# A change to a kernel

A Trainium2 kernel in raw Bass. Each change is traced through the code before it is run; then its result is given, and at the end why.

## The inputs

From the reference program:

~~~python
D_MODEL = 1024
BATCH = 1
SEQ = 256
DEPTH = 1
D_MIX = D_MODEL
ATTN_HEAD_DIM = 64
ATTN_HEADS = (D_MIX // 2) // ATTN_HEAD_DIM
ATTN_KV_HEADS = 2
ATTN_WIDTH = ATTN_HEADS * ATTN_HEAD_DIM
ATTN_KV_WIDTH = ATTN_KV_HEADS * ATTN_HEAD_DIM
WINDOW = 128
BLOCK = 128
ROPE_THETA = 10000.0
GLA_HEADS = 4
GLA_WIDTH = D_MIX - ATTN_WIDTH
GLA_DV = GLA_WIDTH // GLA_HEADS
GLA_DK = GLA_DV // 2
GLA_QK_WIDTH = GLA_HEADS * GLA_DK
GLA_GATE_RANK = 16
GLA_GATE_TAU = 16.0
GLA_CHUNK = 64
D_FF = 2816
PLE_DIM = 256
EPS = 1e-6
IN_SIZES = (ATTN_WIDTH, ATTN_KV_WIDTH, ATTN_KV_WIDTH,
            GLA_QK_WIDTH, GLA_QK_WIDTH, GLA_WIDTH, GLA_GATE_RANK, GLA_WIDTH)
D_IN = sum(IN_SIZES)
DEPTH_2 = 2
N_AB_LAYERS = (DEPTH_2 + 1) // 2
N_C_LAYERS = DEPTH_2 // 2
M_HEADS = 4
M_QK_DIM = 64
M_V_DIM = 128
M_CHUNK = 64
GATE_SOFTCAP = 15.0
G_HEADS = 4
G_K_DIM = 128
G_V_DIM = 128
G_CHUNK = 64
SHORT_CONV = 4
C_HEADS = 8
C_K_DIM = D_MODEL // C_HEADS
C_V_DIM = D_MODEL // C_HEADS
C_CHUNK = 32
def setup_inputs(seed=0):
    out = dict(first_inputs(seed))
    for name, value in second_inputs(seed + 1).items():
        if name != "x":
            out[name + "_2"] = value
    return out
def setup_inputs(seed=0):
    import zlib
    import numpy as np
    out = dict(_drawn_inputs(seed))
    spreads = {}
    factors = {'q_norm': 6.104,
     'k_norm': 5.215,
     'attn_sinks': 31.34,
     'ple_gate_norm': 3.801,
     'ffn_conv_b_2': 2.739}
    for name, (base, spread) in spreads.items():
        noise = np.random.default_rng([zlib.crc32(name.encode()), seed]).standard_normal(out[name].shape)
        drawn = base * np.exp(spread * noise) if base else spread * noise
        out[name] = __import__('jax').numpy.asarray(drawn.astype(out[name].dtype))
    for name, factor in factors.items():
        out[name] = (out[name] * factor).astype(out[name].dtype)
    return out
~~~

## The kernel

This version passes the check below. Parts that the changes do not touch are left out, as marked.

~~~python
from contextlib import ExitStack
import numpy as np
import concourse.bass as bass
from concourse import mybir
F32 = mybir.dt.float32
F32R = mybir.dt.float32r
U32 = mybir.dt.uint32
ALU = mybir.AluOpType
ACT = mybir.ActivationFunctionType
AX_X = mybir.AxisListType.X
P = 128
SEQ = 256
NT = SEQ // P
D = 1024
KC = D // P
# ... lines 16 to 19 left out
BANK = 512
# ... lines 21 to 62 left out
    def after(self, name):
        if self.numbered is None:
            return self.sem("pe_done"), 1
        s, n = self.numbered[name]
        return self.sem(s), n
def build(nc, A, out, numbered, stop=None):
    const_at, _ = shape_constants()
    ctx = ExitStack()
    with ctx:
        steps = Steps(nc, ctx, numbered)
        after = steps.after
        def sb(name, shape, dt=F32):
            return ctx.enter_context(nc.sbuf_tensor(name, shape, dt))
        def sem(name):
            return ctx.enter_context(nc.semaphore(name))
# ... lines 78 to 80 left out
        xh = sb("xh", [P, KC, SEQ], F32R)
        xl = sb("xl", [P, KC, SEQ], F32R)
# ... lines 83 to 87 left out
        small = sb("small", [P, 1792])
        zero_r = sb("zero_r", [P, P], F32R)
        arena = sb("arena", [P, 13824])
        psum = ctx.enter_context(nc.psum_tensor("psum", [P, 8, BANK], F32))
# ... lines 92 to 100 left out
        def bank(b, a=0, n=BANK):
            return psum[:, b, a:a + n]
# ... lines 103 to 108 left out
        nrm = arena[:, 11776:13824].rearrange("p (t d) -> p t d", t=NT)
# ... lines 110 to 114 left out
        lo_done = sem("lo_done")
        used = sem("used")
# ... lines 117 to 141 left out
        def pool_gain(pool, name):
# ... lines 143 to 146 left out
            for v in GAINS[n][1]:
                pool.dma_start(gain[:, n % 2, at:at + v.shape[0]], v.partition_broadcast(P)).then_inc(gains_in[n % 2], 16)
# ... lines 149 to 161 left out
        first_slot, total_slots = {}, 0
        for part, slots in PARTS:
            first_slot[part] = total_slots
            total_slots += slots
        def sp_slot(sp, s, i, shape, parts):
            if not (isinstance(i, int) and s + RING * i < RING):
                sp.wait_ge(lo_done, 2 * (s - RING) + 2 + 2 * RING * i)
# ... lines 169 to 198 left out
        def split_hi(act, p, shape=(4, 512), i=0):
            if p % 2 == 0:
                act.wait_ge(loaded[(p // 2) % RING], 32 * (p // 2 // RING + 1) + 32 * i)
            if not (isinstance(i, int) and p + 2 * RING * i < RING):
                act.wait_ge(used, p - RING + 1 + 2 * RING * i)
            r, hi, _ = piece_of(p, shape)
            nc.scalar.activation(hi, r, ACT.Copy).then_inc(hi_done, 1)
        def split_lo(dve, p, shape=(4, 512), i=0):
            dve.wait_ge(hi_done, p + 1 + 2 * RING * i)
            r, hi, lo = piece_of(p, shape)
            nc.vector.tensor_tensor(lo, r, hi.bitcast(F32), ALU.subtract).then_inc(lo_done, 1)
        def weights(p, a, b):
            return (whi[:, p % RING, 0:a * b].rearrange("p (a b) -> p a b", a=a),
                    wlo[:, p % RING, 0:a * b].rearrange("p (a b) -> p a b", a=a))
        def three(pe_out, sh, sl, mh, ml, start, stop):
            nc.tensor.matmul(pe_out, sh, mh, start=start, stop=False, skip_group_check=True)
            nc.tensor.matmul(pe_out, sh, ml, start=False, stop=False, skip_group_check=True)
            return nc.tensor.matmul(pe_out, sl, mh, start=False, stop=stop, skip_group_check=True)
        def pe_turn(pe, X, t, b, to, tile, ready):
            pe.wait_ge(*after(ready))
            for c in range(4):
                last = nc.tensor.transpose(bank(to, c * P, P), tile[:, t, b * BANK + c * P:b * BANK + c * P + P], ident)
            last.then_inc(*steps.did("pe", f"{X}.T{t}{b}"))
        def turned(t, b, at):
            return (bank(at).rearrange("p (c t) -> p c t", c=4),
                    xh[:, 4 * b:4 * b + 4, t * P:t * P + P], xl[:, 4 * b:4 * b + 4, t * P:t * P + P])
        def act_turn(act, X, t, b, at):
            src, hi, _ = turned(t, b, at)
            act.wait_ge(*after(f"{X}.T{t}{b}"))
            nc.scalar.activation(hi, src, ACT.Copy).then_inc(*steps.did("act", f"{X}.xh{t}{b}"))
        def dve_turn(dve, X, t, b, at):
            src, hi, lo = turned(t, b, at)
            dve.wait_ge(*after(f"{X}.xh{t}{b}"))
            nc.vector.tensor_tensor(lo, src, hi.bitcast(F32), ALU.subtract).then_inc(*steps.did("dve", f"{X}.xl{t}{b}"))
        half_power = few.take(64)
        junk, junk2 = few.take(1), few.take(1)
        def pool_rstd(pool, name, total, n, count, scratch):
            nc.gpsimd.tensor_scalar(scratch, total, 1.0 / count, EPS, ALU.mult, ALU.add)\
                .then_inc(*steps.did("pool", f"{name}.mean"))
            pool.wait_ge(*after(f"{name}.mean"))
# ... lines 239 to 241 left out
        POST = {"abo": "abp", "ffn2": "ffn2p", "hgo": "hgp", "ffn3": "ffn3p"}
        BANKS = [(t, b) for t in range(NT) for b in range(2)]
        sums = {}
        def row_sums(X):
            if X not in sums:
                sums[X] = (few.take(4), few.take(NT), few.take(NT))
            return sums[X]
        def cut(tile, t, b):
            return tile[:, t, b * BANK:b * BANK + BANK]
        def product_ready(prev, t, b):
            if (t, b) == (1, 1):
                return used, 2 * (first_slot[prev] + dict(PARTS)[prev])
            return after(f"{prev}.acc{t}{b}")
        def act_squares(act, src, total, t, b, done):
# ... lines 256 to 270 stand in the diff
                for b in range(2):
                    wait_h(act, prev, t, b)
                    act_squares(act, cut(h, t, b), total, t, b, f"{X}.ss{t}{b}")
            def scale(t, b):
                act.wait_ge(*after(f"{X}.r{t}"))
                act.wait_ge(*after(f"{X}.w{t}{b}"))
# ... lines 277 to 287 stand in the diff
                act_turn(act, X, 1, b, 2 + b)
        def wait_h(eng, prev, t, b):
            if prev == "x":
                if b == 0:
                    eng.wait_ge(x_in[t], 16)
# ... lines 293 to 303 stand in the diff
                        .then_inc(*steps.did("pool", f"{Y_}.{ss}m{t}"))
                    pool.wait_ge(*after(f"{Y_}.{ss}{t}1"))
                    pool.wait_ge(*after(f"{Y_}.{ss}m{t}"))
                    nc.gpsimd.tensor_scalar(m, total[:, 2 * t + 1:2 * t + 2], 1.0 / D, m, ALU.mult, ALU.add)\
                        .then_inc(*steps.did("pool", f"{Y_}.{ss}n{t}"))
                    pool.wait_ge(*after(f"{Y_}.{ss}n{t}"))
                    nc.gpsimd.tensor_tensor(r[:, t:t + 1], m, half_power[:, 0:1], ALU.pow)\
                        .then_inc(*steps.did("pool", f"{Y_}.{'pr' if ss == 'ps' else 'r'}{t}"))
        def dve_between(dve, prev, X):
            def product_gain(t, b):
                g = gain_of(dve, POST[prev])
                dve.wait_ge(*after(f"{prev}.ps{t}{b}"))
                nc.vector.tensor_tensor(cut(nrm, t, b), bank(2 * t + b), g[:, b * BANK:b * BANK + BANK], ALU.mult)\
                    .then_inc(*steps.did("dve", f"{prev}.p{t}{b}"))
            def gated(t, b):
                dve.wait_ge(*after(f"ple.g{t}{b}"))
                nc.vector.tensor_tensor(cut(sgm, t, b), cut(sgm, t, b), cut(emb, t, b), ALU.mult).then_inc(*steps.did("dve", f"ple.m{t}{b}"))
# ... lines 321 to 326 left out
            def add(t):
                for b in range(2):
# ... lines 329 to 336 left out
                    elif prev == "ple":
                        dve.wait_ge(*after(f"ple.m{t}{b}"))
# ... lines 339 to 342 left out
            def gained(t, b):
                g = gain_of(dve, X)
                dve.wait_ge(*after(f"{X}.ss{t}{b}"))
# ... lines 346 to 353 left out
            if prev == "x":
# ... lines 355 to 358 left out
                for t, b in BANKS:
                    dve_turn(dve, X, t, b, 2 * t + b)
                return
            if prev in POST or prev == "ple":
                prepare(1)
# ... lines 364 to 387 stand in the diff
                for n, (hi, lo) in enumerate(parts):
                    if (t, b) == (0, 0):
                        pe.wait_ge(lo_done, p + n + 1)
                    wh, wl = weights(p + n, 1, D)
                    last = three(bank(2 * t + b), hi[:, tok], lo[:, tok], wh[:, 0, col], wl[:, 0, col],
                                 start=(start and n == 0), stop=(n == len(parts) - 1))
                    if (t, b) == (1, 1):
# ... lines 395 to 436 stand in the diff
                    kc = 2 * k + kk
# ... lines 438 to 447 stand in the diff
                pe_piece(pe, p + c, hidh[:, q, c, :], hidl[:, q, c, :], False, i)
        def ffn_loop(eng, body):
            body(0)
            with eng.Fori(1, GROUPS // 2) as i:
# ... lines 452 to 460 stand in the diff
                for half in range(2):
                    q = p + 4 + 6 * half
                    pe_gate_up(pe, n, i * 2 + half + 1, (half + 1) % 2, q, i)
# ... lines 464 to 470 left out
        def act_hidden(act, n, g, q, p, i):
            G0 = n * GROUPS
            first = isinstance(g, int) and g == 0
            act.wait_ge(used, p + 2 * RING * i - (0 if first else 2))
            if n < 2:
                nc.scalar.activation(sg[:, q], psum[:, 4 + 2 * q:6 + 2 * q, 0:256], ACT.Silu).then_inc(sg_ready, 1)
# ... lines 477 to 508 left out
        def act_hid_hi(act, n, g, q, p, i):
            act.wait_ge(hp_ready, g + n * GROUPS + 1)
            if not (isinstance(g, int) and g < 2):
                act.wait_ge(used, p - 6 + 2 * RING * i)
# ... lines 513 to 539 left out
        def dve_ffn(dve, n, following):
# ... lines 541 to 557 left out
            first_pieces(split_lo, dve, following, (0, 1))
            dve_hid_lo(dve, n, g, 0)
            if n == 1:
                dve_turn_p(dve)
            first_pieces(split_lo, dve, following, (2, 3))
        def rows(a):
            return a.rearrange("p (b n) -> p b n", b=2)
        def first_pieces(split, eng, st, which):
            for k in which if st in stages else ():
                if st in ("ple", "ab"):
                    first, shape = (2 * first_slot["emb"], (2, D)) if st == "ple" else (2 * first_slot["ab"], (8, 16))
                    split(eng, first + k, shape if k < 2 else (4, 512) if st == "ab" else (2, D))
                else:
                    split(eng, 2 * first_slot[st] + k)
        ALL = slice(None)
# ... lines 573 to 606 left out
        def piece_at(part, u):
            return 2 * (first_slot[part] + 2 * u)
# ... lines 609 to 616 left out
        eT = arena[:, 0:3072].rearrange("p (s k n) -> p s k n", s=3, k=8)
        a_ss, a_r = few.take(20), few.take(20)
# ... lines 619 to 628 stand in the diff
            pe_unit(pe, piece_at(X, 2), columns=[(0, bank(5, 0, 256), True), (128, bank(5, 256, 256), False)],
                    rows=[(256, 272, [bank(6, 0, 16), bank(6, 16, 16)], (True, False))], shape=(4, 272))
        def act_a_rows(act):
            act.wait_ge(used, piece_at("mix0", 2))
            sq = sqa.rearrange("p (t n) -> p t n", t=NT)
            nc.scalar.activation(sq[:, :, 0:512], psum[:, 0:2, :], ACT.Square).then_inc(*steps.did("act", "a.sq"))
            nc.scalar.activation(sq[:, :, 512:640], psum[:, 2:4, 0:128], ACT.Square).then_inc(*steps.did("act", "a.sk"))
            nc.scalar.activation(av, psum[:, 2:4, 128:256], ACT.Copy).then_inc(*steps.did("act", "a.v"))
        def pool_a(pool):
            pool.wait_ge(*after("a.ss"))
            pool_rstd(pool, "a.r", a_ss, 20, 64, a_r)
        def dve_a_sums(dve):
            sq = sqa.rearrange("p (t n) -> p t n", t=NT)
            ss = a_ss.rearrange("p (t k) -> p t k", t=NT)
            dve.wait_ge(*after("a.sk"))
            nc.vector.tensor_reduce(ss, sq.rearrange("p t (k d) -> p t k d", d=64), AX_X, ALU.add)\
                .then_inc(*steps.did("dve", "a.ss"))
        def dve_a_rows(dve):
# ... lines 647 to 663 left out
            for name, n, out_, heads in (("k", kn, kr, 2), ("q", qn, qr, 8)):
# ... lines 665 to 668 left out
                lo, hi = slice(0, 32), slice(32, 64)
                dve.wait_ge(*after(f"a.{name}g"))
                nc.vector.tensor_tensor(o[:, :, :, lo], v[:, :, :, lo], c, ALU.mult).then_inc(*steps.did("dve", f"a.{name}1"))
                nc.vector.tensor_tensor(o[:, :, :, hi], v[:, :, :, hi], c, ALU.mult).then_inc(*steps.did("dve", f"a.{name}2"))
                if name == "q":
                    dve.wait_ge(*after("a.kr"))
                nc.vector.tensor_tensor(t_, v[:, :, :, hi], s, ALU.mult).then_inc(*steps.did("dve", f"a.{name}3"))
                dve.wait_ge(*after(f"a.{name}3"))
                nc.vector.tensor_tensor(o[:, :, :, lo], o[:, :, :, lo], t_, ALU.subtract).then_inc(*steps.did("dve", f"a.{name}4"))
                dve.wait_ge(*after(f"a.{name}4"))
                nc.vector.tensor_tensor(t_, v[:, :, :, lo], s, ALU.mult).then_inc(*steps.did("dve", f"a.{name}5"))
                dve.wait_ge(*after(f"a.{name}5"))
                nc.vector.tensor_tensor(o[:, :, :, hi], o[:, :, :, hi], t_, ALU.add).then_inc(*steps.did("dve", f"a.{name}r"))
# ... lines 682 to 697 left out
        def act_a_turned(act):
            act.wait_ge(*after("a.T"))
            nc.scalar.activation(rows(qT), psum[:, 0:2, :], ACT.Copy).then_inc(*steps.did("act", "a.qT"))
# ... lines 701 to 704 left out
        def pe_a_scores(pe):
            for name in ("a.qT", "a.kT", "g.q", "g.k", "g.glr"):
                pe.wait_ge(*after(name))
            for par in range(2):
                part = slice(64 * par, 64 * par + 64)
# ... lines 710 to 852 left out
        def dve_g_sum(dve):
# ... lines 854 to 856 left out
            for c in range(2):
                part = slice(c * 256, c * 256 + 256)
# ... lines 859 to 872 left out
        def dve_level_l(dve, X, n, half, q, k, e, l, ready=()):
# ... lines 874 to 887 left out
        def pe_g_levels(pe):
            for t in range(NT):
                pe_turn(pe, "mix0o", t, 0, t, mix, "a.mix1")
            for n in range(len(ALL_LEVELS) + 1):
# ... lines 892 to 902 left out
                for par in range(2):
                    part = slice(64 * par, 64 * par + 64)
                    for c in range(2):
# ... lines 906 to 909 left out
                        for t in range(NT):
                            tok = slice(c * 256 + t * P, c * 256 + t * P + P)
# ... lines 912 to 916 left out
        def dve_g_put(dve, n):
            dve.wait_ge(*after(f"g.P{n}"))
            if n == 0:
                nc.vector.tensor_copy(g_cross, psum[:, 4:6, 0:256]).then_inc(*steps.did("dve", "g.put0"))
# ... lines 921 to 931 left out
        def dve_g_levels(dve):
            for n, half in enumerate(ALL_LEVELS):
                ready = ["g.b", "g.q"] if n == 0 else [f"g.l{n - 1}"]
# ... lines 935 to 953 left out
        def act_g_gate(act):
            act.wait_ge(used, piece_at("mix0o", 0))
# ... lines 956 to 975 left out
        def dve_g_out(dve):
# ... lines 977 to 987 left out
            for t in range(NT):
                nc.vector.tensor_tensor(mix[:, t, 512:1024], osq[:, t * 512:t * 512 + 512], sil[:, t, :], ALU.mult)\
                    .then_inc(*steps.did("dve", f"mix0o.n{t}"))
# ... lines 991 to 1021 left out
        def act_mix0(act):
# ... lines 1023 to 1039 left out
            out_splits(split_hi, act, "mix0o", (4, 5))
            act_heads(act, "g", psum[:, 4:6, :], osq.rearrange("p (t n) -> p t n", t=NT), "g.O")
            out_splits(split_hi, act, "mix0o", (6,))
# ... lines 1043 to 1049 stand in the diff
            dve_params(dve)
            split4(split_lo, dve, M(1), which=(2, 3))
            split4(split_lo, dve, M(2), (4, 272))
# ... lines 1053 to 1067 left out
            out_splits(split_lo, dve, "mix0o", (4, 5))
            dve_g_out(dve)
# ... lines 1070 to 1076 stand in the diff
                    last = nc.tensor.transpose(bank(6, c * 256 + t * P, P), p_rows[:, t, c * P:c * P + P], ident)
            last.then_inc(*steps.did("pe", "emb.T"))
        def act_turn_p(act):
            act.wait_ge(*after("emb.T"))
            act.wait_ge(used, 2 * (first_slot["emb"] - 1))
            nc.scalar.activation(hidh[:, 1], bank(6).rearrange("p (c t) -> p c t", c=2), ACT.Copy).then_inc(*steps.did("act", "emb.xh"))
        def dve_turn_p(dve):
            dve.wait_ge(*after("emb.xh"))
            nc.vector.tensor_tensor(hidl[:, 1], bank(6).rearrange("p (c t) -> p c t", c=2), hidh[:, 1].bitcast(F32), ALU.subtract)\
                .then_inc(*steps.did("dve", "emb.xl"))
        def pe_ple(pe):
            pe.wait_ge(*after("emb.xl"))
            p = 2 * first_slot["emb"]
            for c in range(2):
                pe.wait_ge(lo_done, p + c + 1)
                wh, wl = weights(p + c, 1, D)
                for t, b in BANKS:
                    tok, col = slice(t * P, t * P + P), slice(b * BANK, b * BANK + BANK)
# ... lines 1095 to 1104 stand in the diff
        def act_ple(act):
            total = emb_sums[0]
            act.wait_ge(used, 2 * first_slot["ple"])
            for t in range(NT):
                nc.scalar.activation(rows(sgm[:, t, :]), made(t), ACT.Square, accum_out=total[:, t:t + 1])\
# ... lines 1110 to 1116 stand in the diff
            for t in range(NT):
                pool.wait_ge(*after(f"emb.ss{t}"))
                pool_rstd(pool, f"emb.r{t}", total[:, t:t + 1], 1, D, r[:, t:t + 1])
        def dve_ple(dve):
            _, r = emb_sums
            g = gain_of(dve, "emb")
            out_splits(split_lo, dve, "ple", (2, 3))
            for t in range(NT):
                dve.wait_ge(*after(f"emb.r{t}"))
# ... lines 1126 to 1132 stand in the diff
        Y = {"dk": arena[:, 0:1024], "dq": arena[:, 1024:2048], "dv": arena[:, 2048:3072], "mqk": arena[:, 8192:9216]}
        krow, qrow, vb = arena[:, 3072:4096], arena[:, 4096:5120], arena[:, 5120:6144]
# ... lines 1135 to 1150 left out
        def conv_banks(name):
            return {"mqk": (0, 1), "dk": (0, 1), "dq": (6, 7), "dv": (0, 1)}[name]
        def conv_tap(name, k, c):
            if name == "mqk":
# ... lines 1155 to 1165 stand in the diff
            for c in range(4):
                last = nc.scalar.activation(Y[name][:, c * 256:c * 256 + 256], bank(b[c // 2], (c % 2) * 256, 256), ACT.Identity,
# ... lines 1168 to 1178 left out
                last.then_inc(*steps.did("dve", f"{name}.c{k}"))
        def act_conv_silu(act, name):
# ... lines 1181 to 1199 stand in the diff
            z, src = by_t(gz), bank(7, 0, 32).rearrange("p (t n) -> p t n", t=NT)
            b = spread["ab_m_gate_bias_2"].unsqueeze(1).broadcast_to([P, NT, 8])
# ... lines 1202 to 1233 left out
        def pe_gate_sums(pe):
# ... lines 1235 to 1250 left out
            pe.wait_ge(*after("gate.col"))
# ... lines 1252 to 1256 left out
        def dve_gate_rows(dve):
            dve.wait_ge(*after("gate.cum"))
            nc.vector.tensor_copy(gcum, bank(7, 0, 16)).then_inc(*steps.did("dve", "gate.col"))
            dve.wait_ge(*after("gate.col"))
# ... lines 1261 to 1295 left out
        def dve_m_v(dve):
            dve.wait_ge(used, ab_p["mv"] + 4)
# ... lines 1298 to 1301 left out
        def pe_m_scores(pe):
# ... lines 1303 to 1305 left out
            for par in range(2):
                part = slice(64 * par, 64 * par + 64)
# ... lines 1308 to 1434 left out
        def act_delta_start(act):
            for name, dst, b in (("dN", dN, 0), ("dX", dX, 2)):
                act.wait_ge(*after(f"{name}.T"))
                nc.scalar.activation(by_t(dst), psum[:, b:b + 2, :], ACT.Copy).then_inc(*steps.did("act", name))
# ... lines 1439 to 1503 left out
        def dve_delta_out(dve):
# ... lines 1505 to 1528 left out
            nc.vector.tensor_reduce(d_ss, d_sq.rearrange("p (k d) -> p k d", d=P), AX_X, ALU.add).then_inc(*steps.did("dve", "d.ss"))
# ... lines 1530 to 1534 left out
            dve.wait_ge(*after("ab.last"))
            for t in range(NT):
                nc.vector.tensor_tensor(mix[:, t, 512:1024], mix[:, t, 512:1024], gtmp[:, t * 512:t * 512 + 512], ALU.mult)\
                    .then_inc(*steps.did("dve", f"abo.n{t}"))
        def pe_ab(pe):
# ... lines 1540 to 1548 left out
            pe.wait_ge(*after("dq.c0"))
# ... lines 1550 to 1569 left out
        def pe_turn_after(pe):
            for k in range(4):
                if k == 0:
                    pe.wait_ge(*after("d.o1"))
                pe_out(pe, "abo", k)
            for t in range(NT):
                pe_turn(pe, "abo", t, 1, 6 + t, mix, f"abo.n{t}")
            pe_out_last(pe, "abo")
        def act_ab(act):
            S = lambda name, which=(0, 1, 2, 3): split4(split_hi, act, ab_p[name], which=which)
            S("mqk", (2,))
            act_gates(act)
            S("mqk", (3,))
            S("mv", (0, 1, 2))
            act_conv_first(act, "mqk")
            S("mv", (3,))
            S("dk", (0,))
            act_conv_silu(act, "mqk")
# ... lines 1588 to 1606 left out
            act.wait_ge(*after("m.ss"))
            act.wait_ge(*after("m.n"))
            act.wait_ge(used, ab_p["mo"] + 4)
            act.wait_ge(*after("dk.ss"))
            nc.scalar.activation(by_t(arena[:, 9216:10240]), psum[:, 6:8, :], ACT.Sigmoid).then_inc(*steps.did("act", "m.sig"))
            nc.scalar.activation(dE, dE0, ACT.Copy).then_inc(*steps.did("act", "dE"))
            S("dg", (0, 1, 2))
            for name, dst, b in (("kT2", kT2, 4), ("kbT", kbT, 2), ("qT2", qT2, 6)):
                act.wait_ge(*after(f"{name}.T"))
                nc.scalar.activation(rows(dst), psum[:, b:b + 2, :], ACT.Copy).then_inc(*steps.did("act", name))
# ... lines 1617 to 1619 left out
            act.wait_ge(used, ab_p["dg"] + 4)
            act.wait_ge(*after("dat"))
            nc.scalar.activation(by_t(gtmp), psum[:, 6:8, :], ACT.Silu).then_inc(*steps.did("act", "d.gate"))
# ... lines 1623 to 1627 left out
            nc.scalar.activation(by_t(d_sq), mix[:, :, 512:1024], ACT.Square).then_inc(*steps.did("act", "d.osq"))
            out_splits(split_hi, act, "abo", (5,))
# ... lines 1630 to 1636 stand in the diff
            dve_gates(dve)
            dve_gate_logs(dve)
            S("mqk", (3,))
            S("mv", (0, 1, 2))
            dve_conv_rest(dve, "mqk")
            S("mv", (3,))
            dve_m_v(dve)
            dve_gate_rows(dve)
# ... lines 1645 to 1677 left out
            for n in range(len(SOLVE)):
                dve_delta_level(dve, n)
                if n in (3, 4):
                    out_splits(split_lo, dve, "abo", (n - 3,))
            for t in range(NT):
                dve_turn(dve, "abo", t, 0, 6 + t)
            dve_delta_out(dve)
# ... lines 1685 to 1691 stand in the diff
            pool_delta(pool)
            next_gain(pool, gains)
        HW = 4 * SEQ
# ... lines 1695 to 1703 left out
        hu = lambda n: piece_at("hg", n)
# ... lines 1705 to 1726 left out
        def act_h_forget(act, u):
            act.wait_ge(used, hu(u) + 4)
# ... lines 1729 to 1755 left out
        def act_h_q(act, u):
            act.wait_ge(used, hu(2 + u) + 4)
            nc.scalar.activation(hq[u], wide2(4 + 2 * u), ACT.Silu).then_inc(*steps.did("act", f"hq{u}"))
        def act_h_v(act, u):
            act.wait_ge(used, hu(4 + u) + 4)
            act.wait_ge(*after("hg.T11"))
            nc.scalar.activation(mix[:, :, 512 * u:512 * u + 512], psum[:, 4 + 2 * u:6 + 2 * u, :], ACT.Copy, scale=float(P) ** -0.5)\
                .then_inc(*steps.did("act", f"hv{u}"))
        def act_h_gate(act, u):
            act.wait_ge(used, hu(6 + u) + 4)
# ... lines 1766 to 1773 stand in the diff
            X = f"h{u}"
            if n >= 2:
                pe.wait_ge(*after(f"{X}.put{n - 2}"))
            elif u == 1:
# ... lines 1778 to 1807 left out
        def dve_h_levels(dve, u, pieces):
            X = f"h{u}"
            for n, half in enumerate(ALL_LEVELS):
                if n == 0:
                    ready = [f"hb{u}", f"hq{u}", f"hk{u}", "hb1", "hk1"] if u == 0 else ["h0.l7", "hq1"]
                else:
                    ready = [f"{X}.l{n - 1}"]
# ... lines 1815 to 1836 left out
        def act_h_square(act, u):
            act.wait_ge(*after(f"h{u}.O"))
            nc.scalar.activation(by_t(h_sq[u]), psum[:, 6:8, :], ACT.Square).then_inc(*steps.did("act", f"ho{u}.sq"))
        def pool_h(pool, u):
            pool.wait_ge(*after(f"ho{u}.ss"))
            pool_rstd(pool, f"ho{u}.r", h_ss[u], 8, P, h_r[u])
        def dve_h_sums(dve, u):
            dve.wait_ge(*after(f"ho{u}.sq"))
            nc.vector.tensor_reduce(h_ss[u], h_sq[u].rearrange("p (k d) -> p k d", d=P), AX_X, ALU.add).then_inc(*steps.did("dve", f"ho{u}.ss"))
# ... lines 1846 to 1850 left out
        def dve_h_out_gate(dve, u):
            m = mix[:, :, 512 * u:512 * u + 512]
            dve.wait_ge(*after(f"ho{u}.n"))
# ... lines 1854 to 1862 stand in the diff
            pe.wait_ge(*after("hq0"))
            for n in range(4):
# ... lines 1865 to 1892 left out
        def act_hg(act):
# ... lines 1894 to 1925 left out
            for t in range(NT):
                act_turn(act, "hgo", t, 0, 4 + t)
            out_splits(split_hi, act, "hgo", (0, 1))
            act_h_square(act, 1)
            out_splits(split_hi, act, "hgo", (2, 3, 4, 5))
# ... lines 1931 to 1937 stand in the diff
            dve_bounds(dve)
            S(1, (1, 2, 3))
# ... lines 1940 to 1969 left out
            out_splits(split_lo, dve, "hgo", (2, 3))
            dve_h_out_norm(dve, 1)
            dve_h_out_gate(dve, 1)
            out_splits(split_lo, dve, "hgo", (4, 5))
# ... lines 1974 to 1980 stand in the diff
            pool.wait_ge(*after("h0.O"))
            nc.gpsimd.memset(h_at, 0.0).then_inc(*steps.did("pool", "h1.at0"))
            pool_h(pool, 0)
            g = gain_of(pool, "hgh")
            for u in range(2):
                a = by_t(h_sil[u])
                pool.wait_ge(*after(f"hs{u}"))
                nc.gpsimd.tensor_tensor(a, a, g[:, 512 * u:512 * u + 512].unsqueeze(1).broadcast_to([P, NT, 512]), ALU.mult)\
                    .then_inc(*steps.did("pool", "hg.last" if u else "hs0.g"))
# ... lines 1990 to 2045 left out
        STAGES = ["ffn0", "mix0", "ffn1", "ple", "ab", "ffn2", "hg", "ffn3"]
# ... lines 2047 to 2053 stand in the diff
        def _(sp):
            for st in stages:
                if st.startswith("ffn"):
# ... lines 2057 to 2069 left out
        def _(pool):
# ... lines 2071 to 2074 left out
            for prev, st in steps_of:
# ... lines 2076 to 2091 left out
                if st == "ab":
                    pool_ab(pool, gains)
                if st == "hg":
                    pool_hg(pool, gains)
        @block.scalar
        def _(act):
            act_loads(act)
# ... lines 2099 to 2105 stand in the diff
                if st == "mix0":
                    act_mix0(act)
                if st == "ple":
                    act_ple(act)
                if st == "ab":
                    act_ab(act)
                if st == "hg":
                    act_hg(act)
        @block.vector
        def _(dve):
            nc.vector.memset(zero_r[:, :].bitcast(F32), 0.0).then_inc(*steps.did("dve", "zero_r"))
            nc.vector.memset(ones, 1.0).then_inc(*steps.did("dve", "ones"))
# ... lines 2118 to 2124 stand in the diff
                if st == "mix0":
                    dve_mix0(dve)
                if st == "ple":
                    dve_ple(dve)
                if st == "ab":
# ... lines 2130 to 2165 left out
~~~

## The check

Each version is built for the chip and then run in the instruction-level simulator with its race detector on. The run must end, and the outputs must be finite and agree with the reference within bounds. A version can fail by a data race, a semaphore race, a deadlock, NaN or inf, wrong values, a read of memory that it has not written, or a refusal by the build. The simulator fills memory that was never written with NaN and refuses most reads of bytes that still belong to an earlier tile. The race detector takes semaphore waits and drains, with what follows from them, as order. Queue order serves between TensorE's matmuls and transposes, except in the row-tile case below; on another engine it does not order a compute instruction's write after an earlier compute instruction's read, whatever the distance. It also counts as data races, when nothing orders them, two engines on one PSUM bank and 32-partition quadrant, reads included; two matmuls from different row tiles of one tiling mode into one bank and quadrant; and two Pool instructions in which different Q7 cores both read or both write the same 16 partitions, the cores being counted from each operand's start partition. A wait on an engine's compute instruction covers its earlier compute instructions. Most reads of SBUF or PSUM bytes last written under another tensor's name are refused, padding included.

## Change 1, to the kernel above

~~~diff
--- before.py
+++ after.py
@@ -256,15 +256,18 @@
             nc.scalar.activation(cut(nrm, t, b), src, ACT.Square, accum_out=total[:, 2 * t + b:2 * t + b + 1])\
                 .then_inc(*steps.did("act", done))
         def act_between(act, prev, X):
-            if prev in POST:
-                for t, b in BANKS:
+            def product_squares(t, b):
+                if prev in POST:
                     act.wait_ge(*product_ready(prev, t, b))
                     act_squares(act, bank(2 * t + b), row_sums(prev)[0], t, b, f"{prev}.ps{t}{b}")
+            for t, b in BANKS[:3]:
+                product_squares(t, b)
             if prev == "ple":
                 for t, b in BANKS:
                     act.wait_ge(*product_ready(prev, t, b))
                     nc.scalar.activation(cut(sgm, t, b), bank(2 * t + b), ACT.Sigmoid).then_inc(*steps.did("act", f"ple.g{t}{b}"))
             if X is None:
+                product_squares(1, 1)
                 return
             total, _, r = row_sums(X)
             def squares(t):
@@ -277,11 +280,17 @@
                 nc.scalar.activation(cut(nrm, t, b), cut(nrm, t, b), ACT.Identity, scale=r[:, t:t + 1])\
                     .then_inc(*steps.did("act", f"{X}.n{t}{b}"))
             squares(0)
+            product_squares(1, 1)
             scale(0, 0)
             scale(0, 1)
-            squares(1)
-            act_turn(act, X, 0, 0, 0)
-            act_turn(act, X, 0, 1, 1)
+            if prev in POST:
+                act_turn(act, X, 0, 0, 0)
+                act_turn(act, X, 0, 1, 1)
+                squares(1)
+            else:
+                squares(1)
+                act_turn(act, X, 0, 0, 0)
+                act_turn(act, X, 0, 1, 1)
             for b in range(2):
                 scale(1, b)
             for b in range(2):
@@ -293,11 +302,11 @@
             else:
                 eng.wait_ge(*after(f"{prev}.h{t}{b}"))
         def pool_between(pool, prev, X):
-            for Y_, ss in ((prev, "ps"), (X, "ss")):
-                if (ss == "ps" and prev not in POST) or Y_ is None:
-                    continue
-                total, mean, r = row_sums(Y_)
-                for t in range(NT):
+            for t in range(NT):
+                for Y_, ss in ((prev, "ps"), (X, "ss")):
+                    if (ss == "ps" and prev not in POST) or Y_ is None:
+                        continue
+                    total, mean, r = row_sums(Y_)
                     m = mean[:, t:t + 1]
                     pool.wait_ge(*after(f"{Y_}.{ss}{t}0"))
                     nc.gpsimd.tensor_scalar(m, total[:, 2 * t:2 * t + 1], 1.0 / D, EPS, ALU.mult, ALU.add)\
@@ -364,24 +373,37 @@
             gained(0, 0)
             gained(0, 1)
             add(1)
+            dve_turn(dve, X, 0, 0, 0)
+            dve_turn(dve, X, 0, 1, 1)
             gained(1, 0)
             gained(1, 1)
-            dve_turn(dve, X, 0, 0, 0)
-            dve_turn(dve, X, 0, 1, 1)
             dve_turn(dve, X, 1, 0, 2)
             dve_turn(dve, X, 1, 1, 3)
-        def pe_between(pe, X):
-            for t, b in BANKS:
-                pe_turn(pe, X, t, b, 2 * t + b, nrm, f"{X}.n{t}{b}")
+        def pe_between(pe, X, piece):
+            for b in range(2):
+                pe_turn(pe, X, 0, b, b, nrm, f"{X}.n0{b}")
+            for k in range(4):
+                if k == 3:
+                    for b in range(2):
+                        pe_turn(pe, X, 1, b, 2 + b, nrm, f"{X}.n1{b}")
+                if k % 2 == 0:
+                    pe.wait_ge(*after(f"{X}.xl0{k // 2}"))
+                piece(0, k)
+            for k in range(4):
+                if k % 2 == 0:
+                    wait_turned(pe, X, k // 2)
+                piece(1, k)
         def wait_turned(pe, X, b):
             pe.wait_ge(*after(f"{X}.xl1{b}"))
-        def pe_piece(pe, p, hi, lo, start, i=0):
+        def pe_piece(pe, p, hi, lo, start, i=0, tile=None):
             pe.wait_ge(lo_done, p + 1 + 2 * RING * i)
             wh, wl = weights(p, 1, D)
             for t, b in BANKS:
-                tok, col = slice(t * P, t * P + P), slice(b * BANK, b * BANK + BANK)
-                last = three(bank(2 * t + b), hi[:, tok], lo[:, tok], wh[:, 0, col], wl[:, 0, col], start=start, stop=False)
-            last.then_inc(used, 1)
+                if tile in (None, t):
+                    tok, col = slice(t * P, t * P + P), slice(b * BANK, b * BANK + BANK)
+                    last = three(bank(2 * t + b), hi[:, tok], lo[:, tok], wh[:, 0, col], wl[:, 0, col], start=start, stop=False)
+            if tile != 0:
+                last.then_inc(used, 1)
         def pe_last_pieces(pe, X, p, parts, start=False):
             for t, b in BANKS:
                 tok, col = slice(t * P, t * P + P), slice(b * BANK, b * BANK + BANK)
@@ -395,42 +417,43 @@
                         last.then_inc(used, 1)
                 if (t, b) != (1, 1):
                     last.then_inc(*steps.did("pe", f"{X}.acc{t}{b}"))
-        def pe_out(pe, part, k):
-            if k == 0:
+        def pe_out(pe, part, k, tile=None):
+            if k == 0 and tile is None:
                 wait_turned(pe, part, 0)
-            pe_piece(pe, 2 * first_slot[part] + k, xh[:, k, :], xl[:, k, :], k == 0)
+            pe_piece(pe, 2 * first_slot[part] + k, xh[:, k, :], xl[:, k, :], k == 0, tile=tile)
         def pe_out_last(pe, part):
             wait_turned(pe, part, 1)
-            pe_last_pieces(pe, part, 2 * first_slot[part] + 4, [(xh[:, k, :], xl[:, k, :]) for k in range(4, 8)])
-        def pe_unit(pe, p, rows=(), columns=(), shape=(4, 512), which=(0, 1, 2, 3), turned=None):
+            for k in (4, 5):
+                pe_out(pe, part, k)
+            pe_last_pieces(pe, part, 2 * first_slot[part] + 6, [(xh[:, k, :], xl[:, k, :]) for k in (6, 7)])
+        def pe_unit(pe, p, rows=(), columns=(), shape=(4, 512), which=(0, 1, 2, 3), tile=None):
             for k in which:
-                if turned and k % 2 == 0:
-                    wait_turned(pe, turned, k // 2)
                 pe.wait_ge(lo_done, p + k + 1)
                 wh, wl = weights(p + k, shape[0] // 2, shape[1])
                 for kk in range(2):
                     kc = 2 * k + kk
                     for c0, c1, outs, starts in rows:
-                        for t in range(NT):
+                        for t in range(NT) if tile is None else (tile,):
                             tok = slice(t * P, t * P + P)
                             last = three(outs[t], xh[:, kc, tok], xl[:, kc, tok], wh[:, kk, c0:c1], wl[:, kk, c0:c1],
                                          start=(kc == 0 and starts[t]), stop=(kc == KC - 1))
+                    tok = slice(0, SEQ) if tile is None else slice(tile * P, tile * P + P)
                     for c0, o, starts in columns:
-                        last = three(o, wh[:, kk, c0:c0 + P], wl[:, kk, c0:c0 + P], xh[:, kc, :], xl[:, kc, :],
-                                     start=(kc == 0 and starts), stop=(kc == KC - 1))
-                last.then_inc(used, 1)
+                        last = three(o[:, tok], wh[:, kk, c0:c0 + P], wl[:, kk, c0:c0 + P], xh[:, kc, tok], xl[:, kc, tok],
+                                     start=(kc == 0 and starts and tile != 1), stop=(kc == KC - 1))
+                if tile != 0:
+                    last.then_inc(used, 1)
         def out_splits(split, eng, part, which):
             for k in which:
                 split(eng, 2 * first_slot[part] + k, (2, D))
         def split4(fn, eng, p, shape=(4, 512), which=(0, 1, 2, 3)):
             for k in which:
                 fn(eng, p + k, shape)
-        def pe_gate_up(pe, n, g, q, p, i):
+        def pe_gate_up(pe, n, g, q, p, i, which=(0, 1, 2, 3), tile=None):
             if not isinstance(g, int) or n * GROUPS + g >= 2:
                 pe.wait_ge(hid_lo, g + n * GROUPS - 1)
-            for k in range(4):
-                if isinstance(g, int) and g == 0 and k % 2 == 0:
-                    wait_turned(pe, f"ffn{n}", k // 2)
+            a, z = (0, SEQ) if tile is None else (tile * P, tile * P + P)
+            for k in which:
                 pe.wait_ge(lo_done, p + k + 1 + 2 * RING * i)
                 wh, wl = weights(p + k, 2, 512)
                 for kk in range(2):
@@ -438,10 +461,11 @@
                     for c in range(2):
                         for j in range(2):
                             col = slice(256 * j + 128 * c, 256 * j + 128 * c + 128)
-                            last = three(psum[:, 4 + 2 * q + c, 256 * j:256 * j + 256], wh[:, kk, col],
-                                         wl[:, kk, col], xh[:, kc, :], xl[:, kc, :],
-                                         start=(kc == 0 and j == 0), stop=(kc == KC - 1))
-                last.then_inc(used, 1)
+                            last = three(psum[:, 4 + 2 * q + c, 256 * j + a:256 * j + z], wh[:, kk, col],
+                                         wl[:, kk, col], xh[:, kc, a:z], xl[:, kc, a:z],
+                                         start=(kc == 0 and j == 0 and tile != 1), stop=(kc == KC - 1))
+                if tile != 0:
+                    last.then_inc(used, 1)
         def pe_down(pe, n, g, q, p, i):
             pe.wait_ge(hid_lo, g + n * GROUPS + 1)
             for c in range(2):
@@ -452,9 +476,8 @@
                 body(i)
         def pe_ffn(pe, n):
             X = f"ffn{n}"
-            pe_between(pe, X)
             p = 2 * first_slot[X]
-            pe_gate_up(pe, n, 0, 0, p, 0)
+            pe_between(pe, X, lambda t, k: pe_gate_up(pe, n, 0, 0, p, 0, which=(k,), tile=t))
             for b in range(4):
                 nc.tensor.matmul(bank(b), zero_r[:, :], xh[:, 0:2, :], start=True, stop=True, skip_group_check=True)
             def body(i):
@@ -619,10 +642,9 @@
         a_max, a_neg, a_den, a_exs = few.take(16), few.take(16), few.take(16), few.take(16)
         def pe_a_proj(pe):
             X = "mix0"
-            pe_between(pe, X)
-            wait_turned(pe, X, 1)
+            pe_between(pe, X, lambda t, k: pe_unit(pe, piece_at(X, 0), rows=[(0, 512, [bank(0), bank(1)], (True, True))],
+                                                   which=(k,), tile=t))
             pe_params(pe)
-            pe_unit(pe, piece_at(X, 0), rows=[(0, 512, [bank(0), bank(1)], (True, True))])
             pe.wait_ge(*after("params"))
             pe_unit(pe, piece_at(X, 1), rows=[(0, 256, [bank(2, 0, 256), bank(3, 0, 256)], (True, True))],
                     columns=[(256, bank(4, 0, 256), True), (384, bank(4, 256, 256), False)])
@@ -1043,7 +1065,7 @@
             for t in range(NT):
                 act_turn(act, "mix0o", t, 1, 6 + t)
             out_splits(split_hi, act, "mix0o", (7,))
-            first_pieces(split_hi, act, "ffn1", (0, 1))
+            first_pieces(split_hi, act, "ffn1", (0, 1, 2, 3))
         def dve_mix0(dve):
             M = lambda u: piece_at("mix0", u)
             split4(split_lo, dve, M(1), which=(0, 1))
@@ -1070,7 +1092,7 @@
             for t in range(NT):
                 dve_turn(dve, "mix0o", t, 1, 6 + t)
             out_splits(split_lo, dve, "mix0o", (7,))
-            first_pieces(split_lo, dve, "ffn1", (0, 1))
+            first_pieces(split_lo, dve, "ffn1", (0, 1, 2, 3))
         def pe_turn_p(pe):
             for c in range(2):
                 for t in range(NT):
@@ -1095,10 +1117,7 @@
                     last = three(bank(4 + 2 * t + b), hidh[:, 1, c, tok], hidl[:, 1, c, tok], wh[:, 0, col], wl[:, 0, col],
                                  start=(c == 0), stop=(c == 1))
                 last.then_inc(used, 1)
-            pe_between(pe, "ple")
-            wait_turned(pe, "ple", 1)
-            for k in range(4):
-                pe_out(pe, "ple", k)
+            pe_between(pe, "ple", lambda t, k: pe_out(pe, "ple", k, tile=t))
             pe_out_last(pe, "ple")
         def made(t):
             return psum[:, 4 + 2 * t:6 + 2 * t, :]
@@ -1110,7 +1129,7 @@
                     .then_inc(*steps.did("act", f"emb.ss{t}"))
             out_splits(split_hi, act, "ple", range(2, 8))
             act.wait_ge(*after("emb.ss1"))
-            first_pieces(split_hi, act, "ab", (0, 1))
+            first_pieces(split_hi, act, "ab", (0, 1, 2, 3))
         emb_sums = few.take(NT), few.take(NT)
         def pool_ple(pool):
             total, r = emb_sums
@@ -1126,7 +1145,7 @@
                 nc.vector.scalar_tensor_tensor(rows(emb[:, t, :]), made(t), r[:, t:t + 1], rows(g), ALU.mult, ALU.mult)\
                     .then_inc(*steps.did("dve", f"emb.e{t}"))
             out_splits(split_lo, dve, "ple", (4, 5, 6, 7))
-            first_pieces(split_lo, dve, "ab", (0, 1))
+            first_pieces(split_lo, dve, "ab", (0, 1, 2, 3))
         ab_p = {"small": 2 * first_slot["ab"]}
         for n, name in enumerate(("mqk", "mv", "dk", "dq", "dv", "mo", "dg")):
             ab_p[name] = ab_p["small"] + 2 + 4 * n
@@ -1155,11 +1174,12 @@
                 return conv_m[:, k * 4 + c:k * 4 + c + 1]
             c += {"dq": 0, "dk": 4, "dv": 8}[name]
             return conv_g[:, k * 12 + c:k * 12 + c + 1]
-        def pe_conv_unit(pe, name, ready=()):
+        def pe_conv_unit(pe, name, ready=(), which=(0, 1, 2, 3), tile=None):
             for r in ready:
                 pe.wait_ge(*after(r))
             b = conv_banks(name)
-            pe_unit(pe, ab_p[name], columns=[(c * P, bank(b[c // 2], (c % 2) * 256, 256), c % 2 == 0) for c in range(4)])
+            pe_unit(pe, ab_p[name], columns=[(c * P, bank(b[c // 2], (c % 2) * 256, 256), c % 2 == 0) for c in range(4)],
+                    which=which, tile=tile)
         def act_conv_first(act, name):
             act.wait_ge(used, ab_p[name] + 4)
             b = conv_banks(name)
@@ -1181,19 +1201,22 @@
             act.wait_ge(*after(f"{name}.c0"))
             nc.scalar.activation(Y[name], Y[name], ACT.Silu).then_inc(*steps.did("act", f"{name}.y"))
         def pe_ab_first(pe):
-            pe_between(pe, "ab")
-            wait_turned(pe, "ab", 1)
-            for k in range(2):
-                pe.wait_ge(lo_done, ab_p["small"] + k + 1)
-                wh, wl = weights(ab_p["small"] + k, 4, 16)
-                for kk in range(4):
-                    kc = 4 * k + kk
-                    for t in range(NT):
-                        tok = slice(t * P, t * P + P)
-                        last = three(bank(7, t * 16, 16), xh[:, kc, tok], xl[:, kc, tok], wh[:, kk, :], wl[:, kk, :],
-                                     start=(kc == 0 and t == 0), stop=(kc == KC - 1))
-                last.then_inc(used, 1)
-            pe_conv_unit(pe, "mqk")
+            def piece(t, k):
+                if k == 0:
+                    for m in range(2):
+                        if m == 1:
+                            pe.wait_ge(*after(f"ab.xl{t}1"))
+                        pe.wait_ge(lo_done, ab_p["small"] + m + 1)
+                        wh, wl = weights(ab_p["small"] + m, 4, 16)
+                        for kk in range(4):
+                            kc = 4 * m + kk
+                            tok = slice(t * P, t * P + P)
+                            last = three(bank(7, t * 16, 16), xh[:, kc, tok], xl[:, kc, tok], wh[:, kk, :], wl[:, kk, :],
+                                         start=(kc == 0 and t == 0), stop=(kc == KC - 1))
+                        if t == 1:
+                            last.then_inc(used, 1)
+                pe_conv_unit(pe, "mqk", which=(k,), tile=t)
+            pe_between(pe, "ab", piece)
             pe_unit(pe, ab_p["mv"], rows=[(0, 512, [bank(2), bank(3)], (True, True))])
         def dve_gates(dve):
             dve.wait_ge(used, ab_p["small"] + 2)
@@ -1630,7 +1653,7 @@
             for t in range(NT):
                 act_turn(act, "abo", t, 1, 6 + t)
             out_splits(split_hi, act, "abo", (6, 7))
-            first_pieces(split_hi, act, "ffn2", (0, 1))
+            first_pieces(split_hi, act, "ffn2", (0, 1, 2, 3))
         def dve_ab(dve):
             S = lambda name, which=(0, 1, 2, 3): split4(split_lo, dve, ab_p[name], which=which)
             S("mqk", (2,))
@@ -1685,7 +1708,7 @@
             for t in range(NT):
                 dve_turn(dve, "abo", t, 1, 6 + t)
             out_splits(split_lo, dve, "abo", (6, 7))
-            first_pieces(split_lo, dve, "ffn2", (0, 1))
+            first_pieces(split_lo, dve, "ffn2", (0, 1, 2, 3))
         def pool_ab(pool, gains):
             next_gain(pool, gains)
             pool_ab_masks(pool)
@@ -1766,8 +1789,9 @@
             if u == 1:
                 act.wait_ge(*after("h0.P8"))
             nc.scalar.activation(by_t(h_sil[u]), psum[:, 4:6, :], ACT.Silu).then_inc(*steps.did("act", f"hs{u}"))
-        def pe_h_columns(pe, n, b):
-            pe_unit(pe, hu(n), columns=[(c * P, bank(b + c // 2, (c % 2) * 256, 256), c % 2 == 0) for c in range(4)])
+        def pe_h_columns(pe, n, b, which=(0, 1, 2, 3), tile=None):
+            pe_unit(pe, hu(n), columns=[(c * P, bank(b + c // 2, (c % 2) * 256, 256), c % 2 == 0) for c in range(4)],
+                    which=which, tile=tile)
         def pe_h_piece(pe, n, k, b):
             pe_unit(pe, hu(n), rows=[(0, 512, [bank(b), bank(b + 1)], (True, True))], which=(k,))
         def pe_h_level(pe, u, n):
@@ -1854,9 +1878,7 @@
             dve.wait_ge(*after("hg.last" if u else "hs0.g"))
             nc.vector.tensor_tensor(m, m, by_t(h_sil[u]), ALU.mult).then_inc(*steps.did("dve", f"hgo.m{u}"))
         def pe_hg(pe):
-            pe_between(pe, "hg")
-            wait_turned(pe, "hg", 1)
-            pe_h_columns(pe, 0, 0)
+            pe_between(pe, "hg", lambda t, k: pe_h_columns(pe, 0, 0, which=(k,), tile=t))
             pe_h_columns(pe, 1, 2)
             pe_h_columns(pe, 2, 4)
             pe_h_columns(pe, 3, 6)
@@ -1931,7 +1953,7 @@
             for t in range(NT):
                 act_turn(act, "hgo", t, 1, 4 + t)
             out_splits(split_hi, act, "hgo", (6, 7))
-            first_pieces(split_hi, act, "ffn3", (0, 1))
+            first_pieces(split_hi, act, "ffn3", (0, 1, 2, 3))
         def dve_hg(dve):
             S = lambda n, which=(0, 1, 2, 3): split4(split_lo, dve, hu(n), which=which)
             S(1, (0,))
@@ -1974,7 +1996,7 @@
             for t in range(NT):
                 dve_turn(dve, "hgo", t, 1, 4 + t)
             out_splits(split_lo, dve, "hgo", (6, 7))
-            first_pieces(split_lo, dve, "ffn3", (0, 1))
+            first_pieces(split_lo, dve, "ffn3", (0, 1, 2, 3))
         def pool_hg(pool, gains):
             pool.wait_ge(*after("hd1.ln"))
             nc.gpsimd.memset(h_at, 0.0).then_inc(*steps.did("pool", "h0.at0"))
@@ -2047,7 +2069,6 @@
         stages = STAGES[:STAGES.index(stop) + 1] if stop else STAGES
         ENDS = dict(zip(STAGES, ["ffn0", "mix0o", "ffn1", "ple", "abo", "ffn2", "hgo", "ffn3"]))
         steps_of = list(zip(["x"] + [ENDS[st] for st in stages], stages + [None]))
-        LATE = ("x", "mix0o", "ple", "abo", "hgo")
         following = dict(zip(stages, stages[1:] + [None]))
         block = ctx.enter_context(nc.Block())
         @block.sync
@@ -2099,7 +2120,7 @@
             first_pieces(split_hi, act, "ffn0", (0, 1))
             for prev, st in steps_of:
                 act_between(act, prev, st)
-                if prev in LATE:
+                if prev == "x":
                     first_pieces(split_hi, act, st, (2, 3))
                 if st and st.startswith("ffn"):
                     act_ffn(act, int(st[3]), following[st])
@@ -2118,7 +2139,7 @@
             first_pieces(split_lo, dve, "ffn0", (0, 1))
             for prev, st in steps_of:
                 dve_between(dve, prev, st)
-                if prev in LATE:
+                if prev == "x":
                     first_pieces(split_lo, dve, st, (2, 3))
                 if st and st.startswith("ffn"):
                     dve_ffn(dve, int(st[3]), following[st])
~~~

### Trace

1. Inventory, in diff order.
- `act_between`: the (1,1) squares move after `squares(0)`. For prev in POST, tile 0 turns precede `squares(1)`. Touches banks 0-3, `nrm`, `row_sums`.
- `pool_between`: tile loop outermost. Touches mean and rstd columns.
- `dve_between`: tile 0 turns before `gained(1, *)`. Reads banks 0, 1; writes `xl`.
- `pe_between`: takes `piece`; tile 0 pieces 0-2 run before tile 1's turns into banks 2, 3.
- `pe_piece`, `pe_out`, `pe_unit`, `pe_gate_up`: a `tile` argument; `used` rises only when tile is not 0.
- `pe_out_last`: pieces 4, 5 become plain, 6, 7 last.
- `pe_ffn`, `pe_a_proj`, `pe_ple`, `pe_ab_first`, `pe_hg`: call the new `pe_between`.
- `first_pieces` gets (0,1,2,3) after mix0, ple, ab, hg; `LATE` becomes `"x"` only.

2. Accumulation flags first. `pe_gate_up` has `start=(kc == 0 and j == 0 and tile != 1)`. With q=0, bank 4: tile 0, j=0 starts at columns 0:128 and clears the bank's bits. Tile 0, j=1 writes 256:384 onto clear bits and overwrites. Tile 1 later writes 128:256 and 384:512 without start. By the Trainium skill's "PSUM — Partial Sum Buffer" page, bits are set per column in a quadrant, so those columns are still clear and get overwritten at kc=0. Later kc values add. The column form of `pe_unit` follows the same pattern, and its row form, in the one call that passes `tile` (mix0's first unit), gives each tile its own bank. In ab, bank 7 starts only at t=0, with tile 1 in columns 16:32. The flags hold.

3. Counts on `used`. Each piece runs once with tile 0 (no increment) and once with tile 1 (increment), so totals are unchanged. The weight slot stays held until tile 1 has read it. In `act_hidden`, two groups of six pieces advance the count by 2*RING, which makes RING 6. Splitting ffn1 piece 3 early needs `used >= p_ffn1 + 3 - 6 + 1` = mix0o + 6, and mix0o pieces 0 to 5 now increment before the last pair. No cycle there.

4. Stages ffn0 and mix0 under the new PE order. At k=0 the PE waits for `xl00`, then writes. For ffn the target is banks 4, 5, away from turned data in 0-3. The zeroing of banks 0-3 follows the wait on `xl11` at k=2 of the second loop. In mix0, tile 0 writes bank 0 only, whose readers `xh00` and `xl00` are finished. Tile 1 writes bank 1 after `xl10`. The DVE issues `xl01` before `xl10`, and a wait covers the engine's earlier instructions. Both stages close.

5. ple. The call is `pe_between(pe, "ple", lambda t, k: pe_out(pe, "ple", k, tile=t))`. Tile 0's turns place b=0 in bank 0 and b=1 in bank 1. At k=0 the wait is `after("ple.xl00")`. Then `pe_piece(..., tile=0)` visits (0,0) and (0,1), and `three(bank(2 * t + b), ...)` writes bank 0 and then bank 1. Is bank 1 free? Its readers are ACT `act_turn(act, X, 0, 1, 1)` and DVE `dve_turn(dve, X, 0, 1, 1)`, both issued after their b=0 counterparts. `xl00` waits on `xh00` only, so it orders neither `xh01` nor `xl01` before the PE write.

6. Could another wait cover it? `pe_out` skips `wait_turned` when tile is not None. `pe_piece` waits `lo_done >= p_ple + 1`. `pe_ple` uses two emb pieces, so `first_pieces` for ple, starting at emb, gives emb 0, emb 1, ple 0, ple 1, all in `dve_ffn` before `dve_between`. That count was reached before any turn, so it covers no read of bank 1. The removed `wait_turned(pe, "ple", 1)` was the wait that covered all four reads. The PE start write to bank 1 and the DVE read of bank 1 are unordered on every quadrant, and the overwritten data would also spoil `xl`. Tile 1 repeats the pattern: after `xl10`, piece (1,0) writes banks 2 and 3 while `xl11` may be reading bank 3.

7. Further on in ple, k=2 needs `lo_done >= p_ple + 3`. ACT splits ple 2 in `out_splits(split_hi, act, "ple", range(2, 8))` and DVE in `out_splits(split_lo, dve, "ple", (2, 3))`, both after their `between` routines. Those routines contain the tile 1 turns, which wait for `ple.T10` and `ple.T11`. The PE issues these at k=3, after piece (0,2). PE waits for DVE, DVE for ACT, ACT for PE: a closed cycle. The stall comes after pieces (0,0) and (0,1) have been issued.

8. ab. Bank 7 products with m=1 wait for `ab.xl{t}1` before the conv touches banks 0, 1, so the bank order closes here. The lookahead does not: `first_pieces` covers small 0, 1 and mqk 0, 1, while piece (0,2) needs mqk 2, split by `S("mqk", (2,))` after `dve_between`. This is the same cycle, later.

9. hg. `pe_h_columns(0, 0)` puts c=2, 3 in bank 1 at k=0 after `hg.xl00` alone, so step 5's hazard returns. Its four pieces are split early, so no cycle arises there.

10. Reordered ACT and Pool work. Pool's mean and rstd instructions keep their named waits, only grouped by tile. `product_squares(1, 1)` keeps `product_ready`. DVE lines before `gained(0, 0)` are partly left out, so their exact order is not judged. PE's turn of tile 1 waits for `n10` and `n11`.

11. Weighing. Two faults stand on printed lines, both in ple. The bank 1 conflict arises at piece (0,0): nothing orders the PE write against the ACT and DVE reads of tile 0's second half. The cycle stops the run only at piece (0,2). `xl01` follows `xl00` directly and does not depend on the stalled piece, so both bank 1 accesses should execute before the stall. The race is therefore expected first. A deadlock report is the main alternative if races are reported only for a run that ends.

Verdict before the run: it fails with a data race (chance of passing: 3 in 100).

### Result

The version deadlocked.

~~~text
DeadlockException: Deadlock detected!
simulate(): machine quiescent with 61 timeline(s) still parked — deadlock:
  core 0 I-1043: parked on SemWait { wait: SyncWait { sync_type: semaphore, id: 126, ant_name: Some("pe_done"), wait_mode: sem_ge_imm, wait_value: Some(3), wait_reg: None }, receive_overhead_ns: 8 }
  core 0 I-2685: parked on SemWait { wait: SyncWait { sync_type: semaphore, id: 125, ant_name: Some("act_done"), wait_mode: sem_ge_imm, wait_value: Some(11), wait_reg: None }, receive_overhead_ns: 7 }
[cut]
~~~

## Trying a fix

Counted in printed order, `pe_done` 3 is `ffn0.T10` and `act_done` 11 is `ffn0.xh10`: ACT and DVE await tile 1's turns already in ffn0, which step 4 calls closed. `first_pieces` gives ffn0 two pieces; 2 and 3 follow the between routines. PE's `if k == 3` puts the turns behind `piece(0, 2)`, so `lo_done >= 3` never comes. Steps 7 and 8 name the same cycle in ple and ab; turning at `k == 2` serves all three. ab holds another: `piece(0, 3)` needs mqk 3, split on DVE after `dve_gates`, which waits for both `small` increments on `used`, given only at `piece(1, 0)`. mqk 3 must precede the gates. Step 5's bank conflict, and step 9's, need both halves awaited in ple and hg.

~~~diff
--- before.py
+++ after.py
@@ -383,14 +383,15 @@
             for b in range(2):
                 pe_turn(pe, X, 0, b, b, nrm, f"{X}.n0{b}")
+            half = 1 if X in ("ple", "hg") else 0
             for k in range(4):
-                if k == 3:
+                if k == 2:
                     for b in range(2):
                         pe_turn(pe, X, 1, b, 2 + b, nrm, f"{X}.n1{b}")
                 if k % 2 == 0:
-                    pe.wait_ge(*after(f"{X}.xl0{k // 2}"))
+                    pe.wait_ge(*after(f"{X}.xl0{max(half, k // 2)}"))
                 piece(0, k)
             for k in range(4):
                 if k % 2 == 0:
-                    wait_turned(pe, X, k // 2)
+                    wait_turned(pe, X, max(half, k // 2))
                 piece(1, k)
         def wait_turned(pe, X, b):
@@ -1601,7 +1602,6 @@
         def act_ab(act):
             S = lambda name, which=(0, 1, 2, 3): split4(split_hi, act, ab_p[name], which=which)
-            S("mqk", (2,))
+            S("mqk", (2, 3))
             act_gates(act)
-            S("mqk", (3,))
             S("mv", (0, 1, 2))
             act_conv_first(act, "mqk")
@@ -1657,8 +1657,7 @@
         def dve_ab(dve):
             S = lambda name, which=(0, 1, 2, 3): split4(split_lo, dve, ab_p[name], which=which)
-            S("mqk", (2,))
+            S("mqk", (2, 3))
             dve_gates(dve)
             dve_gate_logs(dve)
-            S("mqk", (3,))
             S("mv", (0, 1, 2))
             dve_conv_rest(dve, "mqk")
~~~

Pieces 0 and 1 are split early in every stage, so PE reaches tile 1's turns and the between routines can end before piece 2 is awaited. mqk 3 needs only `used >= ab_p["small"]`, met once ple is finished, so no new wait on `small` arises. Waiting for `xl01` and `xl11` frees the written banks in ple and hg. The remaining risk is an order in the left-out gate, parameter or ffn lines; it looks modest. Chance of passing: 80 in 100.

The patched version passed the check.

The run confirms that the deadlock is gone and that no race is reported; nothing was run on a chip. The patch cures the fault. `piece(0, 2)` gives up its place ahead of tile 1's turns, even in stages with four early splits. In hg the wait for `xl11` at `k == 0` is more order than needed, since that unit writes only banks 0 and 1. The bound `used >= ab_p["small"]` for mqk 3 rests on a RING of 6, which step 3 derives from `act_hidden` because the line that sets `RING` is left out. PE's own wait is not among the printed messages; it is read from the code. No hunk was tested alone.

## Why change 1 failed

In the kernel's code each engine runs its own stream in order, so a wait can be met only if the increment that it needs does not stand behind another wait of the same cycle. Before the change `pe_between` issued all four turns and no product, so ACT and DVE could finish their between routines and split the later pieces. In ab the products on `small` likewise preceded every mqk piece, so `dve_gates` was served before mqk 3 was needed. The same waits would hang a chip.

The bank races have another rule: a PE write, with start or without, may enter a bank and quadrant only when it is ordered after the other engines' accesses there. `wait_turned(pe, "ple", 1)` and `wait_turned(pe, "hg", 1)` gave that order.

The trace in hindsight. Step 4 went wrong: it tested banks for ffn0 and ended "Both stages close" without counting splits. The printed `first_pieces(split_hi, act, "ffn0", (0, 1))`, with `(2, 3)` after `act_between`, shows the cycle. Step 7 found this pattern in ple and step 8 in ab, but neither was carried back to the earliest stage. Step 8 also stopped at mqk 2 and missed the second cycle of ab, through `dve_gates` and mqk 3.

Step 11 therefore ranked the bank 1 race in ple first, although the run stops in ffn0 and never reaches ple. Its count of two faults, both in ple, was also false: the ffn0 cycle was missing from it, and steps 8 and 9 had already found a cycle in ab and a race in hg. The races of steps 5, 6 and 9 read correctly from the code, but no run reached them unpatched. Step 6's remark that ple pieces 0 and 1 are split in advance stands.

To carry over. When a change puts weight-consuming work ahead of a step that the splitting engines wait for, such as a transpose or an increment of `used`, count for every stage, beginning with the first and its separate prologue, which pieces are split before the splitting engines wait on that step. A cycle found in a later stage should be tested in all earlier ones before faults are ranked.
